# A change to a kernel

A Trainium2 kernel in raw Bass. Each change is traced through the code before it is run; then its result is given, and at the end why.

## The inputs

From the reference program:

~~~python
D_MODEL = 1024
BATCH = 1
SEQ = 256
DEPTH = 2
CHUNK = 64
N_MIXERS = 3
ROPE_THETA = 500000.0
EPS = 1e-6
NEG = -1e30
SWA_HEADS = 16
SWA_KV_HEADS = 2
SWA_HEAD_DIM = 64
SWA_WINDOW = 128
SWA_WINDOW_CHUNKS = SWA_WINDOW // CHUNK
SWA_ROT_DIM = SWA_HEAD_DIM // 4
SWA_QKV_DIM = (SWA_HEADS + 2 * SWA_KV_HEADS) * SWA_HEAD_DIM
SSM_D_INNER = 2 * D_MODEL
SSM_HEAD_DIM = 64
SSM_HEADS = SSM_D_INNER // SSM_HEAD_DIM
SSM_GROUPS = 8
SSM_STATE = 128
SSM_CONV = 4
SSM_BLOCK = CHUNK
SSM_CONV_DIM = SSM_D_INNER + 2 * SSM_GROUPS * SSM_STATE
SSM_IN_DIM = SSM_D_INNER + SSM_CONV_DIM + SSM_HEADS
MLA_HEADS = 16
MLA_Q_RANK = 768
MLA_KV_RANK = 256
MLA_NOPE_DIM = 64
MLA_ROPE_DIM = 32
MLA_V_DIM = 64
MLA_Q_BLOCK = 128
MLA_DOWN_DIM = MLA_Q_RANK + MLA_KV_RANK + MLA_ROPE_DIM
D_FF = 3584
N_EXPERTS = 8
TOP_K = 2
kernel_name = 'hybrid_swa_ssd_mla_moe_trunk'
~~~

The reference program's inputs, by name, type and shape:

~~~text
x: float32 [1, 256, 1024]
positions: int32 [1, 256]
ln_mix: float32 [2, 1024]
ln_ffn: float32 [2, 1024]
ln_final: float32 [1024]
swa_w_qkv: float32 [1, 1024, 1280]
swa_b_qkv: float32 [1, 1280]
swa_sinks: float32 [1, 16]
swa_w_o: float32 [1, 1024, 1024]
ssm_w_in: float32 [1, 1024, 6176]
ssm_conv_w: float32 [1, 4, 4096]
ssm_conv_b: float32 [1, 4096]
ssm_dt_bias: float32 [1, 32]
ssm_a_log: float32 [1, 32]
ssm_d: float32 [1, 32]
ssm_norm: float32 [1, 2048]
ssm_w_out: float32 [1, 2048, 1024]
mla_w_down: float32 [0, 1024, 1056]
mla_q_norm: float32 [0, 768]
mla_kv_norm: float32 [0, 256]
mla_w_uq: float32 [0, 768, 1536]
mla_w_ukv: float32 [0, 256, 2048]
mla_w_o: float32 [0, 1024, 1024]
ffn_w_gu: float32 [1, 1024, 7168]
ffn_w_down: float32 [1, 3584, 1024]
moe_w_router: float32 [1, 1024, 8]
moe_w_gu: float32 [1, 8, 1024, 7168]
moe_w_down: float32 [1, 8, 3584, 1024]
~~~

## The kernel

This version passes the check below. Parts that the changes do not touch are left out, as marked.

~~~python
import math
from contextlib import ExitStack
import numpy as np
import concourse.bass as bass
from concourse import mybir
ALU = mybir.AluOpType
ACT = mybir.ActivationFunctionType
F32 = mybir.dt.float32
F32R = mybir.dt.float32r
I32 = mybir.dt.int32
BF16 = mybir.dt.bfloat16
AXX = mybir.AxisListType.X
AXXY = mybir.AxisListType.XY
P = 128
T = 256
TT = T // P
D = 1024
# ... lines 18 to 20 left out
HEADS, KV, HD = 16, 2, 64
PAIRS = HEADS // 2
QKV = (HEADS + 2 * KV) * HD
ROT = HD // 4
NF = ROT // 2
# ... lines 26 to 28 left out
NJ = FF // 512
# ... lines 30 to 36 left out
CONV = 4
CT = (DI + 2 * G * N) // P
E = 8
# ... lines 40 to 47 left out
def build(nc, x, positions, ln_mix, ln_ffn, ln_final, swa_w_qkv, swa_b_qkv, swa_sinks, swa_w_o,
# ... lines 49 to 51 left out
    def sb(name, shape, dt=F32):
        align = ALIGN if math.prod(shape[1:]) >= ALIGN // 4 else 32
# ... lines 54 to 56 left out
    with ctx:
# ... lines 58 to 81 left out
        QKV0, WO0, FGU0 = 0, 6, 10
# ... lines 83 to 94 left out
        _, decay_mov, decay_stat, after, ident_r = phase(
            w_hi_again=((SPLIT, SLOT), F32R), decay_mov=((TT, REP, P), F32R), decay_stat=((2, 3, P), F32R),
            after=((P,), F32R), ident_r=((P,), F32R))
# ... lines 98 to 101 left out
        chunk_used = sem("chunk_used")
# ... lines 103 to 116 left out
        invf = sb("invf", [P, NF])
        vT = sb("vT", [P, P])
        cwT = sb("cwT", [P, CONV, CT])
        sinks_in = sb("sinks_in", [P, HEADS])
        sinks = sb("sinks", [P, HEADS])
# ... lines 122 to 126 left out
        pos_i = sb("pos_i", [P, TT], I32)
        st = sb("st", [P, 5, 8])
        trig = sb("trig", [P, 4, TT, 2 * NF])
        column = trig[:].rearrange("p a t f -> p (a t f)")
        sm = sb("sm", [P, TT, 4, HEADS])
        dts = sb("dts", [P, 12, 2 * SH])
        rt = sb("rt", [P, 16, TT * E])
# ... lines 134 to 144 left out
        qkv, kd, qT, kT, vmid, prob, pT, oT_hi, bias_q1, mask_pair = phase(
            qkv=((TT, QKV), F32), kd=((TT, KV, 2, HD), F32), qT=((PAIRS, T), F32), kT=((KV, T), F32),
            vmid=((KV * HD,), F32), prob=((TT, HEADS, P), F32), pT=((HEADS, P), F32),
            oT_hi=((PAIRS, T), F32R), bias_q1=((512,), F32), mask_pair=((2 * CH,), BF16))
        oT_lo, = phase(oT_lo=((PAIRS, T), F32R))
# ... lines 150 to 160 stand in the diff
        z, y, acc, Xdt, arg, M, sq_out, U = phase(
            z=((G, TT, 256), F32), y=((G, TT, 256), F32), acc=((4, T), F32),
            Xdt=((TT, REP * 64), F32), arg=((3, REP, P), F32), M=((3, REP, P), F32),
# ... lines 164 to 166 left out
        sq_sums = rt[:, 10].rearrange("p (t g) -> p t g", t=TT)
# ... lines 168 to 175 left out
        bank = [ctx.enter_context(nc.psum_tensor(f"bank{i}", [P, 512], F32)) for i in range(8)]
# ... lines 177 to 194 left out
        pos_loaded, vec_loaded, bc_loaded, bias_loaded, dtw_loaded = map(
            sem, ("pos_loaded", "vec_loaded", "bc_loaded", "bias_loaded", "dtw_loaded"))
        const_ready, vec_T, vec_sb = map(sem, ("const_ready", "vec_T", "vec_sb"))
        sq_done, var_done, sqrt_done, xs_done, xT_mm, hT_done, h_done = map(
            sem, ("sq_done", "var_done", "sqrt_done", "xs_done", "xT_mm", "hT_done", "h_done"))
        angle_done, trig_done, qkv_mm, qkv_sb, rope_done, qkT_mm, qkT_sb, s_mm, sm_sub, sm_exp = map(
            sem, ("angle_done", "trig_done", "qkv_mm", "qkv_sb", "rope_done", "qkT_mm", "qkT_sb", "s_mm",
                  "sm_sub", "sm_exp"))
        p_ready, pT_mm, pT_sb, o_mm, o_sb, wo_mm = map(
            sem, ("p_ready", "pT_mm", "pT_sb", "o_mm", "o_sb", "wo_mm"))
# ... lines 205 to 230 left out
        hT_his, hT_los, o_los, f_This, c_yThi = map(sem, ("hT_his", "hT_los", "o_los", "f_This", "c_yThi"))
        block = ctx.enter_context(nc.Block())
        @block.sync
# ... lines 234 to 239 stand in the diff
                    width = sum(p[3] for p in pieces)
                    dst = ring[:, n % RING, 0:k * width].rearrange("p (k n) -> p k n", n=width)
                    sp.dma_start(dst[:, :, a:a + w], src).then_inc(slot_loaded[n % RING], 16)
            def experts_chunks(at, e, a, b):
                for c in range(a, b):
                    sp.wait_ge(lo_ready, at * LAYER_CHUNKS + (MOE0 + c - RING + 1))
                    if c < 4 * NJ:
                        k0, k, a, n = gu_chunk(c)
                        src = block_of(moe_w_gu[0, e], k0, k, a, n)
                    else:
                        n = D
                        src = block_of(moe_w_down[0, e], 2 * (c - 4 * NJ), 2, 0, D)
                    dst = ring[:, c % RING, :].rearrange("p (k n) -> p k n", n=n)
                    sp.dma_start(dst, src).then_inc(slot_loaded[c % RING], 16)
            experts_chunks(0, 0, 0, RING)
            sp.wait_ge(r_passes, 1)
            last = sp.value_load(last_i[0:1, 0:1], min_val=E - 1, max_val=2 * E - 1)
            with sp.Fori(0, last, E) as first:
                with sp.Fori(0, E - 1) as e:
# ... lines 259 to 262 left out
            for t in range(TT):
                sp.wait_ge(out_ready, t + 1)
                sp.dma_start(out[0, t * P:(t + 1) * P], xs[:, t]).then_inc(out_stored, 16)
            sp.wait_ge(out_stored, 16 * TT)
        @block.gpsimd
        def _(pool_e):
# ... lines 269 to 279 left out
            for i in range(NF):
                pool_e.memset(invf[:, i:i + 1], float(np.float32(THETA ** (-2.0 * i / ROT))))
# ... lines 282 to 289 left out
                                 pattern=[[1, E], [-1, E]], channel_multiplier=0)
            pool_e.drain()
            pool_e.memset(root_table[:], 0.0).then_inc(const_ready, 1)
# ... lines 293 to 298 stand in the diff
            pool_e.dma_start(dtw[:], block_of(ssm_w_in[0], 0, KD, C0 + G * N, SH)).then_inc(dtw_loaded, 16)
            pool_e.wait_ge(zeros_ready, 1)
            pool_e.wait_ge(f_gate, 1)
# ... lines 302 to 331 left out
        def _(act):
            for t, loaded in enumerate((x0_loaded, x1_loaded)):
                act.dma_start(h[:, t], x[0, t * P:(t + 1) * P]).then_inc(loaded, 16)
            for a, src in ((0, ln_ffn), (16, ssm_norm), (32, ssm_conv_b)):
# ... lines 336 to 344 stand in the diff
                load_roots(q)
                for t in range(TT):
                    act.wait_ge(ready, counts[t])
# ... lines 348 to 352 left out
            def ahead(n):
                while split[0] <= min(n, MOE0 - 1):
                    m = split[0]
                    act.wait_ge(slot_loaded[m % RING], loads_until(m))
                    if m >= SPLIT:
                        act.wait_ge(chunk_used, m - SPLIT + 1)
                    w = sum(p[3] * p[1] for p in stream[m])
                    act.activation(w_hi[:, m % SPLIT, 0:w], ring[:, m % RING, 0:w], ACT.Copy).then_inc(hi_ready, 1)
                    split[0] += 1
# ... lines 362 to 366 left out
            def norm_hi(q, pieces=range(4)):
                for i in pieces:
                    act.wait_ge(hT_done, 4 * q + i + 1)
                    part = (slice(None), slice((i % 2) * 4, (i % 2) * 4 + 4), slice((i // 2) * P, (i // 2 + 1) * P))
                    act.activation(hT_hi[part], hT[part], ACT.Copy).then_inc(hT_his, 1)
            act.wait_ge(const_ready, 1)
# ... lines 373 to 378 left out
            ahead(1)
            act.wait_ge(x1_loaded, 16)
            square(0, 1)
# ... lines 382 to 388 stand in the diff
            ahead(6)
            def heads_T(part):
                if part == 0:
                    act.wait_ge(qkT_mm, 1)
                    act.activation(kT.rearrange("p a (t n) -> p t a n", t=TT),
                                   bank[0][:].rearrange("p (t a n) -> p t a n", t=TT, a=KV), ACT.Copy).then_inc(qkT_sb, 1)
                for t in range(TT):
                    act.wait_ge(qkT_mm, 2 + 2 * part + t)
                    act.activation(qT[:, 4 * part:4 * part + 4, t * P:(t + 1) * P],
                                   bank[6 + t][:].rearrange("p (a b) -> p a b", b=P), ACT.Copy).then_inc(qkT_sb, 1)
            def exponentials(part, t):
                act.wait_ge(sm_sub, 2 * part + t + 1)
                act.activation(of_part(t, 2, part), of_part(t, 2, part), ACT.Exp)
                for p in range(2):
                    for i in range(4):
                        s = p * PAIRS + 4 * part + i
                        ins = act.activation(prob[:, t, s], bank[S_BANKS[part, t][p]][:, i * P:(i + 1) * P], ACT.Exp,
                                             scale=HD ** -0.5, bias=sm[:, t, 1, s:s + 1],
                                             accum_out=sm[:, t, 3, s:s + 1])
                ins.then_inc(sm_exp, 1)
            def weights_T(part, t):
                if part == 1:
                    act.wait_ge(o_mm, t + 1)
                for p in range(2):
                    act.wait_ge(pT_mm, 4 * part + 2 * t + p + 1)
                    s = p * PAIRS + 4 * t
                    act.activation(pT[:, s:s + 4, :], bank[S_BANKS[part, t][p]][:].rearrange("p (a b) -> p a b", b=P),
                                   ACT.Copy).then_inc(pT_sb, 1)
            def heads_out(part, t):
                act.wait_ge(o_mm, 2 * part + t + 1)
# ... lines 419 to 441 stand in the diff
            norm_hi(1, (0, 1))
            ahead(FGU0 + 1)
            act.wait_ge(h_done, 4)
# ... lines 445 to 449 left out
            for j in range(NJ + 1):
                for b in range(TT):
                    if j < NJ:
                        ahead(FGU0 + 4 * j + 3)
                        act.wait_ge(*((f_gate, j + 1), (chunk_used, FGU0 + 4 * j + 2))[b])
# ... lines 455 to 483 left out
            for n in range(4):
                for t in range(TT):
                    i = 2 * n + t
                    ahead(Z0 + 2 * n + 3)
                    if n == 3:
                        act.wait_ge(hn_done, t + 1)
                        act.wait_ge(chunk_used, Z0 + 7 + t)
                        act.activation(hT_hi[:, 4 * t:4 * t + 4], hT[:, 4 * t:4 * t + 4], ACT.Copy).then_inc(hn_hi, 1)
                    act.wait_ge(*((c_z, n + 1), (chunk_used, Z0 + 2 * n + 2))[t])
# ... lines 493 to 498 left out
            for s in range(G + 3):
                tiles = (2 * s, 2 * s + 1, KI + s, KI + G + s)
                if s < G:
                    for i in range(2):
                        act.wait_ge(*((c_proj, s + 1), (chunk_used, GR0 + 2 * s + 2))[i])
                        if s >= 1:
                            act.wait_ge(c_xc, 4 * s)
                        for a in (2 * i, 2 * i + 1):
                            act.activation(acc[:, a], bank[i][:, (a % 2) * T:(a % 2 + 1) * T], ACT.Copy,
                                           scale=cwT[:, CONV - 1, tiles[a]:tiles[a] + 1])
# ... lines 509 to 516 left out
                    for i, ct in enumerate(tiles):
                        act.activation(XC[:, s % 2, i], acc[:, i], ACT.Silu,
                                       bias=vT[:, 48 + ct:49 + ct]).then_inc(c_xc, 1)
# ... lines 520 to 534 left out
                if g >= 0:
# ... lines 536 to 539 left out
                    for k in range(2):
                        act.activation(yT_hi[:, 2 * g + k], bank[7][:, k * T:(k + 1) * T], ACT.Copy,
                                       scale=vT[:, 32 + 2 * g + k:33 + 2 * g + k]).then_inc(c_yThi, 1)
# ... lines 543 to 554 left out
            def ahead_e(at, a, b, depth=HI):
                for c in range(a, b):
                    act.wait_ge(slot_loaded[c % RING], at * (LAYER_CHUNKS // RING * 16)
                                + (slot_base[c % RING] + 16 * (c // RING + 1)))
                    act.wait_ge(chunk_used, at * LAYER_CHUNKS + (MOE0 + c - depth + 1))
# ... lines 560 to 562 left out
            for i in range(4):
# ... lines 564 to 566 left out
                part = (slice(None), slice((i % 2) * 4, (i % 2) * 4 + 4), slice((i // 2) * P, (i // 2 + 1) * P))
# ... lines 568 to 574 left out
            act.activation(rt[:, 2], rt[:, 1], ACT.Exp).then_inc(r_exp, 1)
            for k in range(KD):
                act.wait_ge(first_mm, (1, 1, 2, 2, 3, 3, 4, 5)[k])
                act.activation(xgT_hi[:, k], first_rows[k], ACT.Copy,
                               scale=vT[:, 24 + k:25 + k]).then_inc(first_hi, 1)
# ... lines 580 to 590 left out
            def expert(it, is_last):
# ... lines 592 to 595 left out
                for j, wide in enumerate(WIDE):
                    up = FIRST[j] + 2 * wide
                    ahead_e(it, FIRST[j] + LEAD, up + LEAD)
                    for i in range(wide):
                        act.wait_ge(chunk_used, it * LAYER_CHUNKS + (MOE0 + up))
# ... lines 601 to 628 left out
                for i in range(2):
                    act.wait_ge(*((m_y, it + 1), (chunk_used, it * LAYER_CHUNKS + (MOE0 + LAYER_CHUNKS)))[i])
# ... lines 631 to 640 left out
            for n in range(2):
                for t in range(TT):
                    act.wait_ge(h_final, 2 * n + t + 1)
                    act.activation(xs[:, t, 512 * n:512 * (n + 1)], h[:, t, 512 * n:512 * (n + 1)], ACT.Square,
                                   accum_out=rt[:, 12, 2 * n + t:2 * n + t + 1]).then_inc(sq_final, 1)
# ... lines 646 to 651 left out
        def _(pe):
# ... lines 653 to 656 left out
            def part(pair, *at):
                return tuple(v[(slice(None), *at)] for v in pair)
            def have(n):
                pe.wait_ge(lo_ready, n + 1)
            hTs = (hT_hi, hT_lo)
# ... lines 662 to 682 left out
            def half_product(n, half, t, w, stat, o, start, stop):
                wv = part(chunk(n, w), slice(0, 4))
                for k in range(4):
                    ins = product(o, part(stat, 4 * half + k, slice(t * P, (t + 1) * P)), part(wv, k),
                                  start and k == 0, stop and k == 3)
                return ins
# ... lines 689 to 694 left out
            for t in range(TT):
                for half in range(2):
                    pe.wait_ge(hT_los, 2 * t + half + 1)
                    have(QKV0 + half)
                    ins = half_product(QKV0 + half, half, t, 256, hTs, bank[t][:, 0:256], half == 0, half == 1)
                    if t == 1:
                        ins.then_inc(chunk_used, 1)
# ... lines 702 to 704 left out
            pe.wait_ge(const_ready, 1)
            pe.transpose(bank[7][:, 0:64], vecs[0:64, :], ident[0:64, 0:64])
            pe.transpose(bank[7][:, P:2 * P], cwr[:], ident[:]).then_inc(vec_T, 1)
            for half in range(2):
                have(QKV0 + 2 + half)
                for t in range(TT):
# ... lines 711 to 719 stand in the diff
                    for t in range(TT):
                        for a in range(KV):
                            ins = pe.transpose(bank[0][:, (t * KV + a) * P:(t * KV + a + 1) * P],
                                               kd[:, t, a].rearrange("p a b -> p (a b)"), ident[:])
                    ins.then_inc(qkT_mm, 1)
                else:
                    pe.wait_ge(qkT_sb, 3)
                for t in range(TT):
                    if part == 0 and t == 1:
                        pe.wait_ge(vec_sb, 1)
                    for a in range(4):
                        ins = pe.transpose(bank[6 + t][:, a * P:(a + 1) * P],
                                           qkv[:, t, (4 * part + a) * P:(4 * part + a + 1) * P], ident[:])
                    ins.then_inc(qkT_mm, 1)
            def scores(part, t):
                pe.wait_ge(qkT_sb, 3 * part + 2 + t if part == 0 else 5)
                banks = [bank[S_BANKS[part, t][p]] for p in range(2)]
                if t == 0:
                    for o in banks:
                        pe.matmul(o[0:CH, :].rearrange("p (i b k) -> p i b k", i=4, b=2)[:, :, 1, :], one_row,
                                  hidden_key.unsqueeze(2).to_broadcast([1, 4, CH]), start=True, stop=True)
                for i in range(4):
                    pair = 4 * part + i
                    for c in (2 * t, 2 * t + 1):
                        half = c % 2
                        keys = {0: ((0, 1),), 1: ((0, 2),), 2: ((2, 1), (1, 1)), 3: ((2, 2),)}[c]
                        for b, (kc, n) in enumerate(keys):
                            for p, o in enumerate(banks):
                                r = slice(p * HD, (p + 1) * HD)
                                ins = pe.matmul(o[half * CH:(half + 1) * CH, i * P + b * CH:i * P + (b + n) * CH],
                                                qT[r, pair, c * CH:(c + 1) * CH], kT[r, part, kc * CH:(kc + n) * CH],
                                                start=True, stop=True)
                                if (i, c, b) == (3, 2 * t + 1, len(keys) - 1):
                                    ins.then_inc(s_mm, 1)
            def weights_T(part, t):
                for p in range(2):
                    pe.wait_ge(p_ready, 4 * part + 2 * t + p + 1)
                    for i in range(4):
                        ins = pe.transpose(bank[S_BANKS[part, t][p]][:, i * P:(i + 1) * P],
                                           prob[:, t, p * PAIRS + 4 * part + i], ident[:])
                    ins.then_inc(pT_mm, 1)
            def values(part, t):
                pe.wait_ge(pT_sb, 4 * part + 2 * t + 2)
                o = bank[O_BANK[part, t]][:].rearrange("p (i b n) -> p i b n", i=4, b=2)
                for c in (2 * t, 2 * t + 1):
                    v = (vmid[:, part * HD:(part + 1) * HD] if c == 2 else
                         qkv[:, t, (HEADS + KV + part) * HD:(HEADS + KV + part + 1) * HD])
                    for p in range(2):
                        ins = pe.matmul(o[p * HD:(p + 1) * HD, :, c % 2], v,
                                        pT[:, p * PAIRS + 4 * t:p * PAIRS + 4 * t + 4, (c % 2) * CH:(c % 2 + 1) * CH],
                                        start=True, stop=True)
                ins.then_inc(o_mm, 1)
            oTs = (oT_hi, oT_lo)
            def wo(half, n, t):
# ... lines 774 to 801 stand in the diff
            raw_transposes(0)
            wo(1, 1, 1).then_inc(chunk_used, 1)
            def times_1024(n, stat, outs, done):
                for half in range(2):
                    have(n + half)
                    for t in range(TT):
                        ins = half_product(n + half, half, t, 512, stat, outs[t], half == 0, half == 1)
                        if t == 1 or half == 1:
                            ins.then_inc((done, chunk_used)[t], 1)
            def first_1024(n, stat, outs, done, at, between):
                for t in range(TT):
                    for half in range(2):
                        have(n + half)
                        pe.wait_ge(hT_los, at + 2 * t + half + 1)
                        ins = half_product(n + half, half, t, 512, stat, outs[t], half == 0, half == 1)
                        if t == 1:
                            ins.then_inc(chunk_used, 1)
# ... lines 819 to 825 left out
            first_1024(FGU0, hTs, [bank[0][:], bank[1][:]], f_gate, 4, second_tile)
# ... lines 827 to 835 left out
            for j in range(NJ):
                for gu, done in ((0, f_gate), (1, f_up)):
                    if j >= 1:
                        pe.wait_ge((f_silu, f_h)[gu], 2 * j)
                    if (j, gu) != (0, 0):
                        times_1024(FGU0 + 4 * j + 2 * gu, hTs, [bank[2 * gu + b][:] for b in range(TT)], done)
# ... lines 842 to 844 left out
            def times_rows(n, stat, c, k_tiles, tiles=range(TT)):
                have(n + c)
                wv = chunk(n + c, D)
                for k in range(2):
                    for t in tiles:
                        for i in range(2):
                            ins = product(bank[2 * t + i][:], part(stat, 2 * c + k, slice(t * P, (t + 1) * P)),
                                          part(wv, k, slice(512 * i, 512 * (i + 1))), c == 0 and k == 0,
                                          c == k_tiles // 2 - 1 and k == 1)
                if tiles[-1] == TT - 1:
                    ins.then_inc(chunk_used, 1)
# ... lines 856 to 871 left out
            first_1024(Z0, hTs, [bank[0][:], bank[1][:]], c_z, 8, second_tile)
# ... lines 873 to 879 left out
            for n in range(1, 4):
# ... lines 881 to 894 left out
                times_1024(Z0 + 2 * n, hTs, [bank[(2 * n + t) % 4][:] for t in range(TT)], c_z)
# ... lines 896 to 915 left out
            for s in range(G + 2):
                if s < G:
                    for half in range(2):
                        if half == 1 and s >= 2:
                            cross_decay(s - 2)
                        have(GR0 + 2 * s + half)
# ... lines 922 to 924 left out
                        for i in range(4):
                            if s >= 1 and half == 0 and i % 2 == 0:
                                pe.wait_ge(c_u, 2 * s - 1 + i // 2)
                            for k in range(4):
                                ins = product(bank[i // 2][:, (i % 2) * T:(i % 2 + 1) * T],
                                              part(wv, k, slice(i * P, (i + 1) * P)), part(hTs, 4 * half + k),
                                              half == 0 and k == 0 and i % 2 == 0,
                                              half == 1 and k == 3 and i % 2 == 1)
                            if i == 3 or (i == 1 and half == 1):
                                ins.then_inc((c_proj, chunk_used)[i // 2], 1)
# ... lines 935 to 943 left out
                if g >= 0:
# ... lines 945 to 947 left out
                    for r in range(REP):
                        xr = slice(r * 64, (r + 1) * 64)
# ... lines 950 to 1037 left out
            def expert(it, is_last):
# ... lines 1039 to 1049 left out
                for j, wide in enumerate(WIDE):
                    chunks, k_tiles = 2 * wide, 4 // wide
                    for gu in range(2):
                        if j >= 1:
                            pe.wait_ge((m_silu, m_h)[gu], it * NJ + 2 * j)
                        for q in range(chunks):
# ... lines 1056 to 1058 left out
                            for i in range(wide):
                                for k in range(k_tiles):
                                    ins = product(bank[2 * gu + i][:], part((xgT_hi, xgT_lo), k_tiles * q + k),
                                                  part(wv, k, slice(512 * i, 512 * (i + 1))), q == 0 and k == 0,
                                                  q == chunks - 1 and k == k_tiles - 1)
                            ins.then_inc(chunk_used, 1)
# ... lines 1065 to 1076 left out
                for c in range(2 * NJ):
# ... lines 1078 to 1082 left out
                    for k in range(2):
                        for i in range(2):
                            ins = product(bank[6 + i][:], part((m_hT_hi, m_hT_lo), 2 * c + k),
                                          part(wv, k, slice(512 * i, 512 * (i + 1))), c == 0 and k == 0,
# ... lines 1087 to 1089 left out
                    ins.then_inc(chunk_used, 1)
# ... lines 1091 to 1100 left out
        def _(dve):
            def variance(n, src, var):
                dve.tensor_scalar(src[:, 2:4], src[:, 0:2], 1.0 / n, EPS, ALU.mult, ALU.add).then_inc(var, 1)
            def root(q, n, src, var, rooted, v_inc, rooted_at):
                variance(n, src, var)
                return inverse(src, rooted, rooted_at)
            def inverse(src, rooted, rooted_at, ready=None):
                v, r, i, u = (src[:, 2 * a:2 * a + 2] for a in (1, 2, 3, 0))
# ... lines 1109 to 1122 left out
            def norm(q, gain_at):
# ... lines 1124 to 1127 left out
                for t in range(TT):
                    for k in (0, 4):
                        dve.wait_ge(xT_mm, 4 * q + 2 * t + k // 4 + 1)
                        dve.tensor_tensor(hT[:, k:k + 4, t * P:(t + 1) * P],
                                          bank[4 + 2 * t + k // 4][:].rearrange("p (a b) -> p a b", b=P),
                                          vT[:, gain_at + k:gain_at + k + 4].unsqueeze(2).to_broadcast([P, 4, P]),
# ... lines 1134 to 1138 left out
            def norm_lo(q, i):
                dve.wait_ge(hT_his, 4 * q + i + 1)
                part = (slice(None), slice((i % 2) * 4, (i % 2) * 4 + 4), slice((i // 2) * P, (i // 2 + 1) * P))
                dve.tensor_tensor(hT_lo[part], hT[part], hT_hi[part].bitcast(F32), ALU.subtract).then_inc(hT_los, 1)
            split = [0]
            def ahead(n):
                while split[0] <= min(n, MOE0 - 1):
                    m = split[0]
                    dve.wait_ge(hi_ready, m + 1)
                    w = sum(p[3] * p[1] for p in stream[m])
                    dve.tensor_tensor(w_lo[:, m % SPLIT, 0:w], ring[:, m % RING, 0:w],
                                      w_hi[:, m % SPLIT, 0:w].bitcast(F32), ALU.subtract).then_inc(lo_ready, 1)
                    split[0] += 1
            def piece(i):
                return (slice(None), slice((i % 2) * 4, (i % 2) * 4 + 4), slice((i // 2) * P, (i // 2 + 1) * P))
            def raw_gain(q, i, gain_at):
                dve.wait_ge(xT_mm, 4 * q + i + 1)
                k = gain_at + 4 * (i % 2)
                dve.tensor_tensor(hT[piece(i)], bank[4 + i][:].rearrange("p (a b) -> p a b", b=P),
                                  vT[:, k:k + 4].unsqueeze(2).to_broadcast([P, 4, P]), ALU.mult).then_inc(hT_done, 1)
            dve.wait_ge(gains0_T, 1)
            dve.tensor_copy(vT[:, 0:16], bank[0][:, 0:16]).then_inc(gains0_sb, 1)
# ... lines 1161 to 1176 left out
            def biased(t, a, w, o, bias):
                dve.scalar_tensor_tensor(qkv[:, t, a:a + w], o, inv[:, t:t + 1], bias, ALU.mult, ALU.add)
            dve.wait_ge(bias_loaded, 3 * 16)
# ... lines 1180 to 1213 stand in the diff
                sn = trig[:, 3, :, 0:NF].unsqueeze(2).to_broadcast([P, TT, n, NF])
                cs = trig[:, 3, :, NF:].unsqueeze(2).to_broadcast([P, TT, n, NF])
                tmp = rtmp[:, 0:4 * TT * n * NF].rearrange("p (a t h f) -> p a t h f", a=4, t=TT, f=NF)
                for i, (a, b) in enumerate(((t1, cs), (t2, sn), (t2, cs), (t1, sn))):
                    dve.tensor_tensor(tmp[:, i], a, b, ALU.mult)
                dve.drain()
                dve.tensor_tensor(t1, tmp[:, 0], tmp[:, 1], ALU.subtract)
# ... lines 1221 to 1224 left out
            rope(HEADS, KV)
            for t in range(TT):
                dve.tensor_copy(kd[:, t], qkv[:, t, HEADS * HD:(HEADS + KV) * HD].rearrange("p (a d) -> p a d", a=KV)
# ... lines 1228 to 1241 stand in the diff
                              sinks_in[:].rearrange("p (a b) -> p b a", b=2), -1.0, None, ALU.mult)
# ... lines 1243 to 1249 stand in the diff
                    dve.wait_ge(s_mm, 4 * part + 2 * t + p + 1)
                    s = p * PAIRS + 4 * part
                    dve.tensor_reduce(sm[:, t, 0, s:s + 4],
                                      bank[S_BANKS[part, t][p]][:].rearrange("p (a b) -> p a b", b=P), AXX, ALU.max)
                less = sinks[:].rearrange("p (a x i) -> p x a i", a=2, x=2)[:, part]
                dve.drain()
                dve.scalar_tensor_tensor(of_part(t, 1, part), of_part(t, 0, part), -scale, less, ALU.mult, ALU.min)
                dve.drain()
                dve.tensor_tensor(of_part(t, 2, part), of_part(t, 1, part), less, ALU.subtract).then_inc(sm_sub, 1)
            def normed(part, t):
                dve.wait_ge(sm_exp, 2 * part + t + 1)
                dve.tensor_tensor(of_part(t, 3, part), of_part(t, 3, part), of_part(t, 2, part), ALU.add)
                dve.drain()
                dve.reciprocal(of_part(t, 3, part), of_part(t, 3, part))
                dve.drain()
                for p in range(2):
                    s = p * PAIRS + 4 * part
                    dve.tensor_tensor(prob[:, t, s:s + 4], prob[:, t, s:s + 4],
                                      sm[:, t, 3, s:s + 4].unsqueeze(2).to_broadcast([P, 4, P]),
                                      ALU.mult).then_inc(p_ready, 1)
            def out_lo(part, t):
                dve.wait_ge(o_sb, 2 * part + t + 1)
# ... lines 1272 to 1297 stand in the diff
                dve.wait_ge(*ready)
                hh = h[:, t, 512 * n:512 * (n + 1)]
                dve.tensor_tensor(hh, hh, bank[2 * t + n][:], ALU.add).then_inc(h_done, 1)
            residual(0, 0, (wo_mm, 1))
            residual(0, 1, (wo_mm, 2))
# ... lines 1303 to 1306 left out
            residual(1, 0, (chunk_used, WO0 + 3))
            residual(1, 1, (chunk_used, WO0 + 4))
# ... lines 1309 to 1326 left out
            def f_lo(j):
                for b in range(TT):
                    dve.wait_ge(f_This, 2 * j + b + 1)
                    part = (slice(None), slice(4 * j, 4 * j + 4), slice(b * P, (b + 1) * P))
                    dve.tensor_tensor(f_hT_lo[part], bank[4 + b][:].rearrange("p (a b) -> p a b", b=P),
                                      f_hT_hi[part].bitcast(F32), ALU.subtract).then_inc(f_Tsb, 1)
            for j in range(NJ):
# ... lines 1334 to 1337 left out
                for b in range(TT):
                    dve.wait_ge(*((f_up, j + 1), (chunk_used, FGU0 + 4 * j + 4))[b])
# ... lines 1340 to 1352 left out
            residual(1, 0, (chunk_used, FDN0 + KF // 2))
            residual(1, 1, (chunk_used, FDN0 + KF // 2))
# ... lines 1355 to 1395 left out
            dve.scalar_tensor_tensor(by_t[8], by_t[9], -1.0,
                                     dts[:, 5, 0:SH].unsqueeze(1).to_broadcast([P, TT, SH]), ALU.mult,
# ... lines 1398 to 1400 left out
            for half in range(2):
                dve.tensor_tensor(hT[:, 4 * half:4 * half + 4], hT[:, 4 * half:4 * half + 4],
                                  bank[5][:, 0:T].unsqueeze(1).to_broadcast([P, 4, T]), ALU.mult).then_inc(hn_done, 1)
# ... lines 1404 to 1407 left out
            dve.tensor_tensor(acol[:, 2 * SH:3 * SH], acol[:, 0:SH], bank[7][:, 2 * SH:3 * SH], ALU.subtract)
            dve.drain()
            sums = acol[:, 0:3 * SH].rearrange("p (b h) -> p b h", b=3).unsqueeze(2).to_broadcast([P, 3, 4, SH])
            dve.tensor_copy(M[:, 0, 0:3].rearrange("p b (q h) -> p b q h", q=4), sums).then_inc(c_sums, 1)
            for half in range(2):
                dve.wait_ge(hn_hi, half + 1)
                dve.tensor_tensor(hT_lo[:, 4 * half:4 * half + 4], hT[:, 4 * half:4 * half + 4],
                                  hT_hi[:, 4 * half:4 * half + 4].bitcast(F32), ALU.subtract).then_inc(hn_lo, 1)
            ahead(GR0 + 1)
            def decay_parts():
# ... lines 1418 to 1420 left out
                left = M[:, 1, 0:3]
# ... lines 1422 to 1424 left out
                dve.tensor_tensor(left, whole, rounded, ALU.subtract)
                dve.drain()
                dve.tensor_scalar(left, left, lower, None, ALU.mult)
                dve.drain()
                dve.scalar_tensor_tensor(left, rounded, upper, left, ALU.mult, ALU.add)
                dve.drain()
                dve.tensor_copy(ident_r, ident[:])
                dve.tensor_scalar(after, tri_lt[:], -float(2 ** 100), None, ALU.mult)
                dve.wait_ge(rows_cleared, 2 * (3 * E + 3) * 16)
                dve.tensor_scalar(decay_of, left, bot, top, ALU.mult, ALU.add)
                dve.tensor_scalar(M[:, 2, 0:TT], left[:, 0:TT], top, not_bot, ALU.mult, ALU.add)
                dve.drain()
                dve.tensor_tensor(decay_mov, M[:, 2, 0:TT].unsqueeze(2).to_broadcast([P, TT, REP, P]),
                                  of_head.unsqueeze(1).unsqueeze(3).to_broadcast([P, TT, REP, P]),
# ... lines 1439 to 1442 left out
            for s in range(G + 3):
                if s < G:
                    dve.wait_ge(c_u, 2 * s + 2)
                    for tap in range(CONV - 1):
                        for i, ct in enumerate((2 * s, 2 * s + 1, KI + s, KI + G + s)):
                            ins = dve.scalar_tensor_tensor(acc[:, i], U[:, i, tap:tap + T], cwT[:, tap, ct:ct + 1],
# ... lines 1449 to 1482 left out
                if g >= 0:
                    dve.wait_ge(c_sq, 2 * (g + 1))
                    dve.wait_ge(c_yThi, 2 * g + 2)
                    for k in range(2):
                        dve.scalar_tensor_tensor(yT_lo[:, 2 * g + k], bank[7][:, k * T:(k + 1) * T],
                                                 vT[:, 32 + 2 * g + k:33 + 2 * g + k],
                                                 yT_hi[:, 2 * g + k].bitcast(F32), ALU.mult,
                                                 ALU.subtract).then_inc(c_yTsb, 1)
# ... lines 1491 to 1501 left out
            def ahead_e(at, a, b):
                for c in range(a, b):
                    dve.wait_ge(hi_ready, at * LAYER_CHUNKS + (MOE0 + c + 1))
                    dve.wait_ge(chunk_used, at * LAYER_CHUNKS + (MOE0 + c - SPLIT + 1))
                    dve.tensor_tensor(w_lo[:, c % SPLIT], ring[:, c % RING], w_hi[:, c % HI].bitcast(F32),
                                      ALU.subtract).then_inc(lo_ready, 1)
            ahead_e(0, 0, 1)
            for t in range(TT):
                dve.wait_ge(*((so_first, 1), (chunk_used, SO0 + KI // 2))[t])
# ... lines 1511 to 1545 left out
            dve.tensor_tensor(r3[1], r3[1], inv.unsqueeze(2).to_broadcast([P, TT, E]), ALU.mult).then_inc(r_max, 1)
# ... lines 1547 to 1562 left out
            dve.tensor_scalar(last_i[:], rt[:, 9, 1:2], float(E - 1), None, ALU.add).then_inc(r_passes, 1)
# ... lines 1564 to 1607 left out
            def rows_split(it):
                for i in range(2):
                    dve.wait_ge(xg_hi, it * 2 + (i + 1))
                    dve.tensor_tensor(xgT_lo[:, 4 * i:4 * i + 4], bank[i][:].rearrange("p (a b) -> p a b", b=P),
                                      xgT_hi[:, 4 * i:4 * i + 4].bitcast(F32), ALU.subtract).then_inc(xg_lo, 1)
            def expert(it, is_last):
                def m_lo(f):
                    dve.wait_ge(m_This, it * NJ + (f + 1))
                    dve.tensor_tensor(m_hT_lo[:, 4 * f:4 * f + 4, :],
                                      bank[4 + f % 2][:].rearrange("p (a b) -> p a b", b=P),
                                      m_hT_hi[:, 4 * f:4 * f + 4, :].bitcast(F32), ALU.subtract).then_inc(m_Tsb, 1)
                def hidden(j):
                    for i in range(WIDE[j]):
                        f = 2 * j + i
                        dve.wait_ge(chunk_used, it * LAYER_CHUNKS + (MOE0 + FIRST[j] + 4 * WIDE[j]))
# ... lines 1623 to 1660 left out
            dve.wait_ge(chunk_used, last * LAYER_CHUNKS + (MOE0 + LAYER_CHUNKS))
# ... lines 1662 to 1691 left out
~~~

## The check

Each version is built for the chip and then run in the instruction-level simulator with its race detector on. The run must end, and the outputs must be finite and agree with the reference within bounds. A version can fail by a data race, a semaphore race, a deadlock, NaN or inf, wrong values, a read of memory that it has not written, or a refusal by the build. The simulator fills memory that was never written with NaN and refuses most reads of bytes that still belong to an earlier tile.

## Change 1, to the kernel above

~~~diff
--- before.py
+++ after.py
@@ -150,11 +150,11 @@
         one_row, hidden_key = mask_pair[0:1, 0:CH], mask_pair[0:1, CH:CH + 1]
         bias_q0 = prob[:].rearrange("p a b c -> p (a b c)")[:, 0:512]
         bias_kv = prob[:].rearrange("p a b c -> p (a b c)")[:, 512:768]
-        rtmp = pT[:].rearrange("p a b -> p (a b)")[:, 0:4 * TT * HEADS // 2 * NF]
+        rtmp = pT[:, 4:8].rearrange("p a b -> p (a b)")[:, 0:4 * TT * HEADS // 2 * NF]
         vecs = pT[:, 8]
         cwr = pT[:, 9]
         gains0 = pT[:, 10]
-        S_BANKS = {(0, 0): (1, 2), (0, 1): (3, 0), (1, 0): (4, 5), (1, 1): (6, 7)}
+        S_BANKS = {(0, 0): (0, 1), (0, 1): (2, 3), (1, 0): (4, 5), (1, 1): (6, 7)}
         O_BANK = {(0, 0): 1, (0, 1): 3, (1, 0): 4, (1, 1): 6}
         f_hT_hi, f_hT_lo = phase(f_hT_hi=((KF, T), F32R), f_hT_lo=((KF, T), F32R))
         f_sg, f_hh = xs[:, 0].rearrange("p (t n) -> p t n", t=TT), xs[:, 1].rearrange("p (t n) -> p t n", t=TT)
@@ -234,6 +234,10 @@
         def _(sp):
             sp.dma_start(gains0[0:16, :], ln_mix.rearrange("l (k p) -> (l k) p", p=P)).then_inc(gains0_loaded, 16)
             for n, pieces in enumerate(stream):
+                if n == 2:
+                    for t in range(TT):
+                        sp.dma_start(pos_i[:, t:t + 1], positions[0, t * P:(t + 1) * P].unsqueeze(1)
+                                     ).then_inc(pos_loaded, 16)
                 if n >= RING:
                     sp.wait_ge(lo_ready, n - RING + 1)
                 for src, k, a, w in pieces:
@@ -293,6 +297,34 @@
             pool_e.wait_ge(slot_loaded[1], 16)
             for dst, a in ((bias_kv, 1024), (bias_q0, 0), (bias_q1, 512)):
                 pool_e.dma_start(dst, swa_b_qkv[0, a:a + dst.shape[-1]].partition_broadcast(P)).then_inc(bias_loaded, 16)
+            pool_e.wait_ge(pos_loaded, 32)
+            posf = rt[:, 0, 0:TT]
+            pool_e.tensor_copy(posf, pos_i[:])
+            pool_e.drain()
+            for t in range(TT):
+                for i in range(2):
+                    pool_e.tensor_scalar(trig[:, 0, t, i * NF:(i + 1) * NF], invf[:], posf[:, t:t + 1], None, ALU.mult)
+            pool_e.drain()
+            for i, quarter in ((0, 0.0), (1, 0.25)):
+                f = slice(i * NF, (i + 1) * NF)
+                pool_e.tensor_scalar(trig[:, 1, :, f], trig[:, 0, :, f], 1.0 / (2 * math.pi), quarter, ALU.mult, ALU.add)
+            pool_e.drain()
+            pool_e.tensor_scalar(trig[:, 1], trig[:, 1], 12582912.0, None, ALU.add)
+            pool_e.drain()
+            pool_e.tensor_scalar(trig[:, 1], trig[:, 1], 12582912.0, None, ALU.subtract)
+            pool_e.drain()
+            left, src = 2 * math.pi, trig[:, 0]
+            for bits in (5, 13, 21, 60):
+                part = float(np.float32(left)) if bits == 60 else math.floor(left * 2.0 ** bits) / 2.0 ** bits
+                left -= part
+                pool_e.tensor_scalar(trig[:, 3], trig[:, 1], -part, None, ALU.mult)
+                pool_e.drain()
+                pool_e.tensor_tensor(trig[:, 2], trig[:, 3], src, ALU.add)
+                pool_e.drain()
+                src = trig[:, 2]
+            pool_e.tensor_scalar(trig[:, 2, :, NF:], trig[:, 2, :, NF:], math.pi / 2, None, ALU.add)
+            pool_e.drain()
+            pool_e.tensor_scalar(trig[:, 2], trig[:, 2], -3.1415925, 3.1415925, ALU.max, ALU.min).then_inc(angle_done, 1)
             for dst, src in ((sinks_in, swa_sinks), (dtb, ssm_dt_bias), (alog, ssm_a_log), (dsk, ssm_d)):
                 pool_e.dma_start(dst[:], src[0].partition_broadcast(P)).then_inc(bc_loaded, 16)
             pool_e.dma_start(rw[:], moe_w_router[0].rearrange("(k p) e -> p k e", p=P)).then_inc(bc_loaded, 16)
@@ -336,9 +368,6 @@
                 rows = src.rearrange("l (k p) -> (l k) p", p=P)
                 act.dma_start(vecs[a:a + rows.shape[0], :], rows).then_inc(vec_loaded, 16)
             act.dma_start(cwr, ssm_conv_w[0].rearrange("j (k p) -> (j k) p", p=P)).then_inc(vec_loaded, 16)
-            for t in range(TT):
-                act.dma_start(pos_i[:, t:t + 1], positions[0, t * P:(t + 1) * P].unsqueeze(1)
-                              ).then_inc(pos_loaded, 16)
             def load_roots(q):
                 act.activation(root_table[:, q:q + 1], ones[:, q:q + 1], ACT.Sqrt)
             def norm(q, ready, counts):
@@ -382,7 +411,7 @@
             norm_hi(0, (2, 3))
             ahead(2)
             norm_root(0)
-            ahead(4)
+            ahead(3)
             act.wait_ge(angle_done, 1)
             act.activation(trig[:, 3], trig[:, 2], ACT.Sin).then_inc(trig_done, 1)
             act.activation(root_table[:, 7:8], ones[:, 7:8], ACT.Exp)
@@ -419,23 +448,23 @@
                 act.activation(oT_hi[:, 4 * part:4 * part + 4, t * P:(t + 1) * P],
                                bank[O_BANK[part, t]][:].rearrange("p (a b) -> p a b", b=P), ACT.Copy).then_inc(o_sb, 1)
             heads_T(0)
+            exponentials(0, 0)
             ahead(7)
-            exponentials(0, 0)
-            heads_T(1)
             exponentials(0, 1)
             weights_T(0, 0)
+            heads_out(0, 0)
+            heads_T(1)
             weights_T(0, 1)
-            heads_out(0, 0)
+            exponentials(1, 0)
             heads_out(0, 1)
-            exponentials(1, 0)
             ahead(8)
             exponentials(1, 1)
             weights_T(1, 0)
             ahead(9)
+            heads_out(1, 0)
             weights_T(1, 1)
-            heads_out(1, 0)
+            ahead(10)
             heads_out(1, 1)
-            ahead(10)
             load_roots(1)
             act.wait_ge(h_done, 2)
             square(1, 0)
@@ -711,9 +740,6 @@
                     ins = half_product(QKV0 + 2 + half, half, t, 512, hTs, bank[2 + t][:], half == 0, half == 1)
                     if t == 1 or half == 1:
                         ins.then_inc((qkv_mm, chunk_used)[t], 1)
-            have(QKV0 + 4)
-            half_product(QKV0 + 4, 0, 0, 512, hTs, bank[4][:], True, False)
-            half_product(QKV0 + 4, 0, 1, 512, hTs, bank[5][:], True, False).then_inc(chunk_used, 1)
             def heads_T(part):
                 pe.wait_ge(rope_done, part + 1)
                 if part == 0:
@@ -774,28 +800,31 @@
                 have(WO0 + 2 * half + n)
                 pe.wait_ge(o_los, 2 * half + t + 1)
                 return half_product(WO0 + 2 * half + n, half, t, 512, oTs, bank[2 * t + n][:], half == 0, half == 1)
+            have(QKV0 + 4)
+            half_product(QKV0 + 4, 0, 0, 512, hTs, bank[4][:], True, False)
             heads_T(0)
+            half_product(QKV0 + 4, 0, 1, 512, hTs, bank[5][:], True, False).then_inc(chunk_used, 1)
+            scores(0, 0)
+            scores(0, 1)
             have(QKV0 + 5)
             half_product(QKV0 + 5, 1, 0, 512, hTs, bank[4][:], False, True).then_inc(qkv_mm, 1)
             half_product(QKV0 + 5, 1, 1, 512, hTs, bank[5][:], False, True).then_inc(chunk_used, 1)
-            scores(0, 0)
-            scores(0, 1)
+            weights_T(0, 0)
+            values(0, 0)
             heads_T(1)
+            weights_T(0, 1)
             scores(1, 0)
+            wo(0, 0, 0)
             scores(1, 1)
-            weights_T(0, 0)
-            weights_T(0, 1)
-            values(0, 0)
             values(0, 1)
-            wo(0, 0, 0)
+            wo(0, 1, 0)
             wo(0, 0, 1).then_inc(chunk_used, 1)
             weights_T(1, 0)
-            wo(0, 1, 0)
+            wo(0, 1, 1).then_inc(chunk_used, 1)
             weights_T(1, 1)
             values(1, 0)
-            wo(0, 1, 1).then_inc(chunk_used, 1)
+            wo(1, 0, 0).then_inc(wo_mm, 1)
             values(1, 1)
-            wo(1, 0, 0).then_inc(wo_mm, 1)
             wo(1, 1, 0).then_inc(wo_mm, 1)
             wo(1, 0, 1).then_inc(chunk_used, 1)
             pe.wait_ge(h_done, 2)
@@ -1180,34 +1209,10 @@
             for t in range(TT):
                 dve.wait_ge(*((qkv_mm, 1), (chunk_used, 2))[t])
                 biased(t, 1024, 256, bank[t][:, 0:256], bias_kv)
-            ahead(4)
-            dve.wait_ge(pos_loaded, 32)
-            dve.wait_ge(const_ready, 1)
-            posf = rt[:, 0, 0:TT]
-            dve.tensor_copy(posf, pos_i[:])
-            dve.drain()
-            for t in range(TT):
-                for i in range(2):
-                    dve.tensor_scalar(trig[:, 0, t, i * NF:(i + 1) * NF], invf[:], posf[:, t:t + 1], None, ALU.mult)
-            dve.drain()
-            for i, quarter in ((0, 0.0), (1, 0.25)):
-                f = slice(i * NF, (i + 1) * NF)
-                dve.tensor_scalar(trig[:, 1, :, f], trig[:, 0, :, f], 1.0 / (2 * math.pi), quarter, ALU.mult, ALU.add)
-            dve.drain()
-            dve.tensor_scalar(trig[:, 1], trig[:, 1], 12582912.0, None, ALU.add)
-            dve.drain()
-            dve.tensor_scalar(trig[:, 1], trig[:, 1], 12582912.0, None, ALU.subtract)
-            dve.drain()
-            left, src = 2 * math.pi, trig[:, 0]
-            for bits in (5, 13, 21, 60):
-                part = float(np.float32(left)) if bits == 60 else math.floor(left * 2.0 ** bits) / 2.0 ** bits
-                left -= part
-                dve.scalar_tensor_tensor(trig[:, 2], trig[:, 1], -part, src, ALU.mult, ALU.add)
-                dve.drain()
-                src = trig[:, 2]
-            dve.tensor_scalar(trig[:, 2, :, NF:], trig[:, 2, :, NF:], math.pi / 2, None, ALU.add)
-            dve.drain()
-            dve.tensor_scalar(trig[:, 2], trig[:, 2], -3.1415925, 3.1415925, ALU.max, ALU.min).then_inc(angle_done, 1)
+            dve.wait_ge(vec_T, 1)
+            dve.tensor_copy(vT[:, 16:80], bank[7][:, 0:64])
+            dve.tensor_copy(cwT[:].rearrange("p a b -> p (a b)"), bank[7][:, P:2 * P]).then_inc(vec_sb, 1)
+            dve.drain()
             def rope(head, n):
                 v = qkv[:, :, head * HD:(head + n) * HD].rearrange("p t (h d) -> p t h d", d=HD)
                 t1, t2 = v[:, :, :, 0:NF], v[:, :, :, NF:2 * NF]
@@ -1228,14 +1233,12 @@
                                 .unsqueeze(2).to_broadcast([P, KV, 2, HD]))
                 src = qkv[(1 - t) * CH:(2 - t) * CH, t, (HEADS + KV) * HD:QKV]
                 dve.tensor_copy(vmid[(1 - t) * CH:(2 - t) * CH, :], src)
+            ahead(4)
             for t in range(TT):
                 dve.wait_ge(*((qkv_mm, 2), (chunk_used, 4))[t])
                 biased(t, 0, 512, bank[2 + t][:], bias_q0)
             dve.drain()
             rope(0, HEADS // 2).then_inc(rope_done, 1)
-            dve.wait_ge(vec_T, 1)
-            dve.tensor_copy(vT[:, 16:80], bank[7][:, 0:64])
-            dve.tensor_copy(cwT[:].rearrange("p a b -> p (a b)"), bank[7][:, P:2 * P]).then_inc(vec_sb, 1)
             ahead(5)
             dve.wait_ge(bc_loaded, 5 * 16)
             dve.tensor_scalar(sinks[:].rearrange("p (b a) -> p b a", b=2),
@@ -1243,7 +1246,6 @@
             dve.drain()
             dve.tensor_tensor(rw[:], rw[:], vT[:, 24:32].unsqueeze(2).to_broadcast([P, KD, E]),
                               ALU.mult).then_inc(rwg_ready, 1)
-            ahead(6)
             scale = HD ** -0.5
             def largest(part, t):
                 for p in range(2):
@@ -1272,26 +1274,27 @@
                 at = (slice(None), slice(4 * part, 4 * part + 4), slice(t * P, (t + 1) * P))
                 dve.tensor_tensor(oT_lo[at], bank[O_BANK[part, t]][:].rearrange("p (a b) -> p a b", b=P),
                                   oT_hi[at].bitcast(F32), ALU.subtract).then_inc(o_los, 1)
+            largest(0, 0)
+            ahead(6)
+            largest(0, 1)
+            normed(0, 0)
             dve.wait_ge(qkv_mm, 3)
             biased(0, 512, 512, bank[4][:], bias_q1)
             dve.wait_ge(chunk_used, 6)
             biased(1, 512, 512, bank[5][:], bias_q1)
             dve.drain()
             rope(HEADS // 2, HEADS // 2).then_inc(rope_done, 1)
-            largest(0, 0)
-            largest(0, 1)
-            normed(0, 0)
+            normed(0, 1)
+            out_lo(0, 0)
             largest(1, 0)
-            normed(0, 1)
+            ahead(7)
             largest(1, 1)
-            ahead(7)
-            out_lo(0, 0)
             out_lo(0, 1)
             normed(1, 0)
             ahead(8)
             normed(1, 1)
+            out_lo(1, 0)
             ahead(9)
-            out_lo(1, 0)
             out_lo(1, 1)
             ahead(10)
             def residual(t, n, ready):
~~~

### Trace

1. Hunks in order.
   - `rtmp` moves to `pT[:, 4:8]`; `S_BANKS` for part 0 becomes (0,1) and (2,3).
   - SP gains the two `pos_i` loads (`pos_loaded`) at stream index 2.
   - Pool gains the angle arithmetic on `rt[:, 0]` and `trig`, ending in `angle_done`.
   - ACT loses the `pos_i` loads; `ahead(4)` becomes `ahead(3)`.
   - ACT's attention order changes, and `ahead(10)` now precedes `heads_out(1, 1)`.
   - PE: the QKV0+4 products move around `heads_T(0)`, and the order of scores, weights, values and `wo` changes.
   - DVE loses the angles; the `vT`/`cwT` copies and `ahead(4)` move; the `largest`/`normed`/`out_lo`/`ahead` order changes.

2. `rtmp` size. HEADS=16, NF=8, TT=2 give 4·2·16//2·8 = 512 elements, and `pT[:, 4:8]` holds 4·128 = 512. `rope(HEADS, KV)` uses 4·2·2·8 = 128 of them. ACT `weights_T(part, t)` writes slots `p*PAIRS + 4*t`: t=0 takes 0–3 and 8–11, t=1 takes 4–7 and 12–15. The part-1 rope may run beside `weights_T(0, 0)`, on disjoint slots. Slots 4–7 are first written by ACT in `weights_T(0, 1)`, after `heads_T(1)`, whose `qkT_mm` follows PE's `rope_done, part + 1` = 2. That closes it. Slots 8–10 hold the vectors; DVE's `vec_T` wait shows 8 and 9 were read before the scores begin.

3. New score banks. Bank 0 holds the kT transposes; `scores(0, 0)` waits `qkT_sb` 2, after ACT copied kT (1). Banks 1, 2 and 3 were read by `biased` before `rope(0, ...)`, which raises `rope_done` 1, awaited in `heads_T(0)`. `values(0, 0)` writes bank 1 after `pT_sb` 2, so ACT has finished with the transposes there. `values(0, 1)` writes bank 3 after `pT_sb` 4. `wo(0,1,0)` into bank 1 has `o_los` 1, and `wo(0,1,1)` into bank 3 has `o_los` 2. No conflict found.

4. Banks 4–7. DVE reads banks 4 and 5 in `biased(..., bias_q1)` before `rope_done` 2; `heads_T(1)` waits for that before `scores(1, 0)`. Banks 6 and 7 are copied by ACT before `qkT_sb` 5, on which both part-1 scores wait. Bank 7's earlier vector transposes are released by `vec_sb`, raised by DVE before the first rope.

5. Positions and angles. SP raises `pos_loaded` to 32, and Pool waits for 32 before `tensor_copy(posf, pos_i[:])`. Pool itself wrote `invf`, with a drain after it. The operands are SBUF ones, legal for Pool, and each core reads only its own partitions. The multiply and add are split through `trig[:, 3]` with drains. ACT overwrites `trig[:, 3]` only after `angle_done`. The former DVE waits on `pos_loaded` and `const_ready` have their replacement on Pool. Any other use of `rt[:, 0]` this early would stand in lines left out.

6. Semaphore order. PE raises `s_mm`, `pT_mm` and `o_mm` in the order (0,0), (0,1), (1,0), (1,1). DVE's `sm_sub`, `p_ready` and `o_los`, and ACT's `sm_exp`, `pT_sb` and `o_sb`, keep that order. Every count still names its intended event.

7. What does `ahead` require on ACT? For chunk m it does `act.wait_ge(chunk_used, m - SPLIT + 1)`. The assignment of SPLIT is left out, but printed lines pin it.
   - SLOT is 2048, since `ring[:, c % RING, :]` is viewed with n=1024 and two k rows.
   - After the SPLIT slots of `w_hi_again` come 1024+768+128+128 = 2048 elements, exactly one more slot; that suggests HI = SPLIT+1.
   - The experts index `c % SPLIT` and `c % HI` afresh at each pass of 4·7 + 2·7 = 42 chunks, with waits of depth SPLIT and HI, so each must divide 42 for slot reuse to be guarded. That leaves (1,2), (2,3) or (6,7).
   - At depth 2, `ahead(FGU0 + 4*j + 3)` before the wait for `FGU0 + 4*j + 2`, and `ahead(Z0 + 2*n + 3)` before `Z0 + 2*n + 2`, each wait for exactly the count that the wait behind them names. Depth 1 would lock at the second of these, at `n` = 3.
   - Six pairs of 8 KiB slots beside the ring would be an unlikely use of SBUF.
   
   SPLIT = 2 is the strongly supported reading.

8. Number `chunk_used` on PE. QKV0, QKV0+1 give 1, 2; the next two give 3, 4; QKV0+4 gives 5, QKV0+5 gives 6. `wo(0,0,1)` gives 7, `wo(0,1,1)` 8, `wo(1,0,1)` 9 and `wo(1,1,1)` 10. DVE's `residual(1, 0, (chunk_used, WO0 + 3))` with WO0=6 confirms that 9 belongs to `wo(1,0,1)`.

9. Run the early trips with depth 2. ACT `ahead(6)` needs 5. That product now follows `heads_T(0)`, which needs only DVE's ropes and `vec_sb`; DVE's `ahead(4)` needs chunk 4's high half, available at `chunk_used` 3. It proceeds. `ahead(7)` needs 6: QKV0+5 requires `lo_ready` 6, supplied by DVE `ahead(5)` before `largest(0, 0)`. It proceeds.

10. Middle trips. `ahead(8)` needs 7, `wo(0,0,1)`: it requires `o_los` 2. ACT has already done `heads_out(0, 1)`, and DVE reaches `out_lo(0, 1)` after `largest(1, 1)`, whose scores follow `wo(0,0,0)` (`o_los` 1, `lo_ready` 7, both available). `wo(0,1,0)` on the way needs `lo_ready` 8, from DVE `ahead(7)`. `ahead(9)` needs 8, `wo(0,1,1)`, which follows `weights_T(1, 0)` on PE and needs nothing more from ACT. Both pass.

11. Last trip. ACT then runs `heads_out(1, 0)`, `weights_T(1, 1)`, `ahead(10)`, `heads_out(1, 1)`. With `split[0]` at 10, `ahead(10)` waits for `chunk_used` ≥ 10−2+1 = 9. The ninth increment is `wo(1, 0, 1).then_inc(chunk_used, 1)`. Inside it stands `pe.wait_ge(o_los, 2 * half + t + 1)` = 4.

12. Who raises `o_los` to 4? DVE `out_lo(1, 1)`, after `dve.wait_ge(o_sb, 2 * part + t + 1)` = 4. `o_sb` 4 is raised only in ACT's `heads_out(1, 1)`, behind `ahead(10)` in ACT's own stream. The Trainium skill's memory page on PSUM states that ScalarE's queue is strict FIFO, so the later copy cannot pass the wait. The cycle is ACT `ahead(10)` → PE `wo(1,0,1)` → DVE `out_lo(1,1)` → ACT `heads_out(1,1)`. Before the change `heads_out(1, 1)` preceded `ahead(10)` and the cycle did not exist.

13. Could another increment reach 9 first? PE stands at `wo(1,0,1)` with 8 counted; the intervening `wo(1,0,0)` and `wo(1,1,0)` raise only `wo_mm`. None is available. At depth 3 the wait would be for 8 and pass, so the finding rests on step 7's derivation.

14. Weighing: banks, overlays and angles close on their waits. The wait cycle does not depend on the schedule, and no race found comes before it. The forecast is that the run will stop in a deadlock at ACT's wait for chunk 10.

Verdict before the run: it deadlocks (chance of passing: 8 in 100).

### Result

The version failed with a data race.

~~~text
RaceCondition: Single-core race (core 0)
WRITE(oT_lo) without proper synchronization with prior op READ(qkv) which is PE instruction #242, but this WRITE is only synchronized with PE instructions through #241.
Prior Instruction I-2659 :  PE Matmult wait:S[qkT_sb]>=3 out=[dt.float32@bank6_set:[[512, 128], [1, 128]]] in=[dt.float32@ident_set:[[128, 128], [1, 128]], dt.float32@qkv_set+512:[[2560, 128], [1, 128]]] start_tensor_calc=True stop_tensor_calc=True is_transpose=True tile_size=(128, 128) tile_position=(0, 0) 
Current Instruction I-7293 : DVE TensorTensor wait:S[o_sb]>=1 out=[dt.float32r@oT_lo_set:[[2048, 128], [256, 4], [1, 128]]] in=[dt.float32@bank1_set:[[512, 128], [1, 512]], dt.float32@oT_hi_set:[[2048, 128], [256, 4], [1, 128]]] op=AluOpType.subtract  update:S[o_los]++1
~~~

## Trying a fix

The message sets DVE's `out_lo(0, 0)` (wait `o_sb` 1, bank 1) against PE's transpose of `qkv` from element 512 into bank 6, in `heads_T(1)`. `oT_lo` overlays `qkv`: this write covers 0-127, 256-383, 512-639 and 768-895, while the transposes read 512-1023 at t=0. `o_sb` 1 proves only `values(0, 0)`, which the PE hunk put before `heads_T(1)`. A repair must prove those reads over: `qkT_mm` 4. A DVE wait supplies that and keeps the new PE order. `out_lo(0, 1)` and both part-1 writes have `o_mm` 2 or more, after `heads_T(1)`; `out_lo(1, 1)` covers 1152-1279, of which `values(1, 0)` reads 1216-1279 before `o_mm` 4. Steps 11 and 12 found a second fault: ACT's `ahead(10)` before `heads_out(1, 1)`, likely a deadlock with SPLIT 2; they swap back.

~~~diff
--- before.py
+++ after.py
@@ -464,6 +464,6 @@
             heads_out(1, 0)
             weights_T(1, 1)
+            heads_out(1, 1)
             ahead(10)
-            heads_out(1, 1)
             load_roots(1)
             act.wait_ge(h_done, 2)
@@ -1286,4 +1286,5 @@
             rope(HEADS // 2, HEADS // 2).then_inc(rope_done, 1)
             normed(0, 1)
+            dve.wait_ge(qkT_mm, 4)
             out_lo(0, 0)
             largest(1, 0)
~~~

`qkT_mm` counts 1 to 3 in part 0, and 4 follows the t=0 reads of part 1. PE reaches it with `rope_done` 2 and `qkT_sb` 3, both supplied before the new DVE wait, so no cycle arises. `heads_out(1, 1)` now needs only `o_mm` 4, and `chunk_used` 9 can follow. The remaining risk is an overlay or a use of `rt[:, 0]` in left-out lines, or a later race hidden by the first; the printed waits otherwise close. Chance of passing: 79 in 100.

The patched version passed the check.

The run confirms that the wait for `qkT_mm` 4 removes the race; the patched version was not run on a chip. That wait cures the fault. It gives up running the first low-half subtraction before the t=0 transposes end. The swap puts `ahead(10)` back and gives up that line of the change; it rests on a guess at the left-out SPLIT, and no run shows it was needed. The element ranges assume that both `phase` calls start together, also left out.

## Why change 1 failed

A write over shared bytes must be ordered after every earlier read of them; between DVE and PE, a semaphore wait has to give that order. The rule rests on the code and the message. Before the change PE ran `heads_T(1)` ahead of `values(0, 0)`, so the wait on `o_sb` covered the transposes too. The Trainium skill's architecture page calls unsynchronised concurrent access a real hazard: a chip could transpose overwritten queries. How often it would was not measured.

The trace in hindsight. No step visited `oT_lo` as an overlay of `qkv`. Step 3 used the moved `values(0, 0)` only for banks, and step 14's "banks, overlays and angles close on their waits" was unchecked, and false, for this pair. Its "no race found comes before it" left the actual stop unseen. The separate printed `phase` calls, the PE order `values(0, 0)`, `heads_T(1)`, and the sole `o_sb` wait of `out_lo` pointed to the race.

The deadlock of steps 11 and 12 is not borne out: the failing version stopped earlier, and the patched version takes the order away. Step 7 claims more for SPLIT = 2 than its lines give. One spare slot's worth of overlays does not prove HI = SPLIT+1, so its three pairs need not be the only ones. Leads that fit depth 2 also fit depth 3, and 3 divides 42. At SPLIT = 3 the last wait is for 8, which `wo(0, 1, 1)` supplies, and the cycle is gone. The counts of steps 9 to 11 for the `ahead` waits hang on the same depth. Step 13 named depth 3 as the escape, yet the verdict stayed firm.

To carry over. When an engine's consumer of a buffer is moved behind the instruction whose semaphore releases an overlaying write, recheck that the writer's wait still covers that consumer, using element ranges of both names.
